# A change to a kernel

A Trainium2 kernel in Tile. Each change is traced through the code before it is run; then its result is given, and at the end why.

## The inputs

From the reference program:

~~~python
D_MODEL = 1024
BATCH = 1
SEQ = 128
DEPTH = 1
DEC_BATCH = 1
DEC_SEQ = 512
PAST_LEN = 128
GRID_W = 64
D_HYENA = 1024
N_HEADS = 16
HEAD_DIM = 64
D_ATTN = N_HEADS * HEAD_DIM
WIN_ROWS_MAX = 8
WIN_COLS = 16
FILTER_EMB = 33
FILTER_BANDS = (FILTER_EMB - 1) // 2
FILTER_HIDDEN = 64
DECAY_TARGET = 1e-2
FAST_DECAY_PCT = 0.3
SLOW_DECAY_PCT = 1.5
MIN_DECAY = math.log(DECAY_TARGET) / SLOW_DECAY_PCT
MAX_DECAY = math.log(DECAY_TARGET) / FAST_DECAY_PCT
DECAY_SHIFT = 0.05
LN_EPS = 1e-5
ALPHA = (2.0 * DEPTH) ** 0.25
BETA = (8.0 * DEPTH) ** -0.25
D_IN = 4 * D_HYENA + 4 * D_ATTN + 2 * D_MODEL
NEG_INF = -1e30
kernel_name = "hyena_natten_gated_deepnorm_step"
_drawn_inputs = setup_inputs
def setup_inputs(seed: int = 0) -> dict:
    key = jax.random.key(seed)
    ks = jax.random.split(key, 24)
    def nrm(k, shape, s):
        return jax.random.normal(k, shape, jnp.float32) * s
    return {
        "x_prompt": nrm(ks[0], (BATCH, SEQ, D_MODEL), 1.0),
        "x_sample": nrm(ks[1], (DEC_BATCH, DEC_SEQ, D_MODEL), 1.0),
        "c": nrm(ks[2], (DEC_BATCH, D_MODEL), 1.0),
        "cache_k": nrm(ks[3], (DEC_BATCH, DEPTH, PAST_LEN, N_HEADS, HEAD_DIM), 1.0),
        "cache_v": nrm(ks[4], (DEC_BATCH, DEPTH, PAST_LEN, N_HEADS, HEAD_DIM), 1.0),
        "c_ctx": nrm(ks[5], (D_MODEL,), 1.0),
        "w_ada": nrm(ks[6], (DEPTH, D_MODEL, 3 * D_MODEL), 0.5 * D_MODEL ** -0.5),
        "b_ada": nrm(ks[7], (DEPTH, 3 * D_MODEL), 0.02),
        "w_in": nrm(ks[8], (DEPTH, D_MODEL, D_IN), D_MODEL ** -0.5),
        "conv_w": nrm(ks[9], (DEPTH, 3, 3 * D_HYENA), 0.5),
        "conv_b": nrm(ks[10], (DEPTH, 3 * D_HYENA), 0.02),
        "filt_w1": nrm(ks[11], (DEPTH, FILTER_EMB, FILTER_HIDDEN), FILTER_EMB ** -0.5),
        "filt_b1": nrm(ks[12], (DEPTH, FILTER_HIDDEN), 0.1),
        "filt_w2": nrm(ks[13], (DEPTH, FILTER_HIDDEN, FILTER_HIDDEN), FILTER_HIDDEN ** -0.5),
        "filt_b2": nrm(ks[14], (DEPTH, FILTER_HIDDEN), 0.1),
        "filt_w3": nrm(ks[15], (DEPTH, FILTER_HIDDEN, 2 * D_HYENA), 0.1 * FILTER_HIDDEN ** -0.5),
        "filt_freq": 1.0 + nrm(ks[16], (DEPTH, 2, FILTER_HIDDEN), 0.1),
        "hyena_d": nrm(ks[17], (DEPTH, D_HYENA), 0.5),
        "rpb": nrm(ks[18], (DEPTH, N_HEADS, 2 * WIN_ROWS_MAX - 1, 2 * WIN_COLS - 1), 0.1),
        "w_bh": nrm(ks[19], (DEPTH, D_HYENA, D_MODEL), BETA * D_HYENA ** -0.5),
        "w_ba": nrm(ks[20], (DEPTH, D_ATTN, D_MODEL), BETA * D_ATTN ** -0.5),
        "w_out": nrm(ks[21], (DEPTH, D_MODEL, D_MODEL), BETA * D_MODEL ** -0.5),
        "ln_g": 1.0 + nrm(ks[22], (DEPTH, D_MODEL), 0.01),
        "ln_b": nrm(ks[23], (DEPTH, D_MODEL), 0.01),
    }
def setup_inputs(seed=0):
    import zlib
    import numpy as np
    out = dict(_drawn_inputs(seed))
    spreads = {}
    factors = {'c': 2.863,
     'cache_k': 8.0,
     'cache_v': 8.0,
     'conv_w': 3.017,
     'conv_b': 8.0,
     'filt_w1': 4.364,
     'filt_b1': 8.0,
     'filt_w2': 4.569,
     'filt_b2': 8.0,
     'filt_w3': 4.2,
     'filt_freq': 8.0,
     'hyena_d': 4.01,
     'rpb': 8.0,
     'w_bh': 3.058,
     'w_ba': 4.928,
     'w_out': 2.879,
     'ln_g': 5.65,
     'ln_b': 5.817}
    for name, (base, spread) in spreads.items():
        noise = np.random.default_rng([zlib.crc32(name.encode()), seed]).standard_normal(out[name].shape)
        drawn = base * np.exp(spread * noise) if base else spread * noise
        out[name] = __import__('jax').numpy.asarray(drawn.astype(out[name].dtype))
    for name, factor in factors.items():
        out[name] = (out[name] * factor).astype(out[name].dtype)
    return out
~~~

## The kernel

This version passes the check below. Parts that the changes do not touch are left out, as marked.

~~~python
import math
from contextlib import ExitStack
import numpy as np
import concourse.bass as bass
import concourse.tile as tile
from concourse import mybir
from concourse._compat import with_exitstack
F32 = mybir.dt.float32
F32R = mybir.dt.float32r
AF = mybir.ActivationFunctionType
ALU = mybir.AluOpType
PSUM = bass.MemoryType.PSUM
D = 1024
LP = 128
LS = 512
NK = 8
NT = 640
# ... lines 18 to 27 left out
T_Q, T_K, T_V, T_GA, T_MH, T_MA, T_BH, T_BA, T_WO = 32, 40, 48, 56, 64, 72, 80, 88, 96
# ... lines 29 to 37 left out
def tile_hyena_natten_step(ctx: ExitStack, tc: tile.TileContext, a, o):
    nc = tc.nc
    P = 128
    def f(ap):
        return ap.bitcast(F32)
# ... lines 43 to 46 left out
    pinned = [True]
    last = []
    def load_to(dst, src):
        ins = nc.sync.dma_start(dst, src)
        last[:] = [ins]
        if pinned[0]:
            tc.keep_in_program_order(ins)
    def weave(main, side, n_main, n_side):
        done, taken = 0, 0
        for _ in main:
            done += 1
            while taken * n_main < done * n_side:
                if next(side, StopIteration) is StopIteration:
                    break
                taken += 1
        for _ in side:
            pass
    def now(gen):
        while True:
            try:
                next(gen)
# ... lines 68 to 70 left out
    const = left.enter_context(tc.tile_pool(name="const", bufs=1))
    wp = left.enter_context(tc.tile_pool(name="wp", bufs=2))
    yhp = left.enter_context(tc.tile_pool(name="yhp", bufs=1))
    hp = right.enter_context(tc.tile_pool(name="hp", bufs=1, side="right"))
# ... lines 75 to 83 left out
    def row(pool, tag, name, dt=F32, bufs=NK + 1, n=NT):
        return pool.tile([P, NT + 4 if tag == "yh" else NT], dt, tag=tag, bufs=bufs, name=name)[:, :n]
    out = {"x0": {}}
    dram = ctx.enter_context(tc.tile_pool(name="dram", bufs=1, space=bass.MemoryType.DRAM))
    yh_d, ya_d, mh_d, ma_d, yu_d = (dram.tile([NK, P, NT], F32, tag=t, name=t) for t in ("yh_d", "ya_d", "mh_d", "ma_d", "yu_d"))
    v_d = dram.tile([4, P, 1280], F32, tag="v_d", name="v_d")
    tok_d = dram.tile([16, P, NT], F32, tag="tok_d", name="tok_d")
    def load_pack(i):
        pack = const.tile([P, sum(n for _, n in PACKS[i])], F32, tag=f"pack{i}", name=f"pack{i}")
        load_to(pack[:], a[f"pack{i}"])
# ... lines 94 to 99 left out
    bss = const.tile([P, 2, NK], F32, tag="bss", name="bss")
    class Rows:
        def __init__(self, tag, name):
            self.most = hp.tile([P, NK - 2, NT], F32R, tag=tag, name=name)
# ... lines 104 to 110 left out
    st = const.tile([P, NK, 32], F32, tag="st", name="st")
    early, raws, banks = {}, {}, {}
    def wraw(i):
        raws[i] = wp.tile([P, 1024], F32, tag="raw", name=f"raw{i}")
        load_to(raws[i][:], a["wall"][i])
    def wtile(i, eng=None, dst=None, width=P):
        if i in early:
            return early.pop(i)
        if i not in raws:
            wraw(i)
        if dst is None:
            wh = wp.tile([P, 1024], F32R, tag="wh", name=f"wh{i}")
            wl = wp.tile([P, 1024], F32R, tag="wl", bufs=3, name=f"wl{i}")
            dst = [wh[:]], [wl[:]]
        raw, n = raws.pop(i), 1024 // len(dst[0])
        if eng == "dma":
            (wh,), (wl,) = dst
            nc.scalar.activation(wl, raw[:], AF.Copy, scale=-1.0)
            nc.gpsimd.dma_start(wl, a["wall"][i], accum_op=ALU.add)
            nc.scalar.activation(wh, raw[:], AF.Copy)
        else:
            for j, (wh, wl) in enumerate(zip(*dst)):
                split(wh, wl, raw[:, n * j : n * j + n], eng)
        return [[w[c // n][:, c % n : c % n + width] for c in range(0, 1024, width)] for w in dst]
# ... lines 135 to 138 left out
    def bank(i, ps_pair=None):
        return ps_pair or [acc(f"mm{i}_{hf}") for hf in range(2)]
    def accumulate(ps, w, k, xh, xl, lead=(0, 1, 2)):
        passes = (w[0], xh), (w[0], xl), (w[1], xh)
        for i in lead:
            wt, x = passes[i]
            for hf in range(2):
                nc.tensor.matmul(
                    ps[hf][:, :HALF], wt[k], x[:, hf * HALF : (hf + 1) * HALF],
                    start=(i == 0 and k == 0), stop=(i == lead[2] and k == NK - 1), skip_group_check=True,
                )
    def proj(i, xh=None, xl=None, eng=None, dst=None):
        if i in banks:
            return banks.pop(i)
        w = wtile(i, eng, dst)
        ps = bank(i)
        for k in range(NK):
            accumulate(ps, w, k, xh[k] if xh else hH[:, k], xl[k] if xl else hL[:, k])
            if k < NK - 1:
# ... lines 158 to 165 left out
    def temp(tag, name, bufs=1):
# ... lines 167 to 192 left out
    def hidden_layers():
        hf1 = temp("u", "hf1", 4)[:64]
        yield from sin_layer(64, out["fs1"], out["fw1"][:33], out["zemb"], hf1)
        hf2 = temp("minus", "hf2")[:]
        yield from sin_layer(P, out["fs2"], out["fw2"][:64], hf1, hf2)
# ... lines 198 to 200 left out
    def ada(ch, ps, raw):
        load_to(raw, a["wada"][ch])
        for t in range(2):
            for j in range(4):
                kt = 4 * t + j
                nc.tensor.matmul(
                    ps[32 * j : 32 * j + 32, :], st[:, kt, :], raw[:, P * kt : P * kt + P],
                    start=(t == 0), stop=(t == 1), skip_group_check=True, tile_position=(0, 32 * j),
                )
    def prologue():
# ... lines 211 to 216 left out
        def work(items, ps):
            for item in items.split():
                if item[0] == "w":
                    for _ in range(int(item[1:])):
                        nc.tensor.matmul(ps[:, 256:], hid[:, :P], hid[:, :256], start=True, stop=True, skip_group_check=True)
                else:
                    i, j = int(item[0]), int(item[1])
                    accumulate(banks[i], early[i], j, hH[:, j], hL[:, j], lead=(0, 1, 2) if j < 1 else (0, 2, 1))
        def begin(i, dst=None, ps_pair=None):
            early[i] = wtile(i, dst=dst)
            banks[i] = bank(i, ps_pair)
        def step(n):
            for _ in range(n):
                next(filt, None)
        th0 = const.tile([P, 2 * NK], F32, tag="th0", name="th0")
# ... lines 232 to 238 left out
        nc.vector.tensor_copy(bss[:, 0], out["bss"][:, :NK])
        nc.vector.tensor_scalar_add(bss[:, 1], out["bss"][:, NK:], 1.0)
        for k in range(NK):
# ... lines 242 to 246 left out
            row_ = hwa.tile([P, 2 * P], F32, tag="fb", bufs=2, name=f"row{k}")
            nc.scalar.activation(row_[:], psa[:, : 2 * P], AF.Copy)
            step(layers[k][0])
            xt = row(yhp, "yh", f"xt{k}")
            load_to(xt[:], a["xT"][:, k])
            if k == 0:
                load_pack(1)
                out["zemb"] = temp("u", "zemb", 4)[:33]
                load_to(out["zemb"], a["zemb"])
# ... lines 256 to 281 left out
            elif k == 1:
                w1 = [row(yhp, "yh", f"w1_{i}", F32R)[:, :512] for i in range(4)]
                begin(1, (w1[:2], w1[2:]), (aux("mm1lo"), aux("mm1hi")))
            elif k == 7:
                w9 = hw.tile([P, 2, 1024], F32R, tag="X", name="w9")
                early[9] = wtile(9, dst=([w9[:, 0]], [w9[:, 1]]))
                load_filter(0)
                out["dft"] = hw.tile([P, 2560], F32, tag="F", name="draw")
                for i in range(2):
                    load_to(out["dft"][:, i * 1280 : i * 1280 + 1280], a["dft"][:, i * 1280 : i * 1280 + 1280])
# ... lines 292 to 298 left out
    def dft_consts():
        raw = out["dft"]
        for i in range(4):
            cs = slice(i * 640, i * 640 + 640)
            for ins in split(dftH[:].rearrange("p a b c d -> p (a b c d)")[:, cs], dftL[:].rearrange("p a b c d -> p (a b c d)")[:, cs], raw[:, cs]):
# ... lines 304 to 310 left out
    def load_decay(q, cls):
        pre[q, cls] = hwa.tile([P, 256], F32, tag="dec", bufs=2, name=f"dec{q}_{cls}")
        load_to(pre[q, cls][:], a["decay"][:, q, cls])
    def load_filter(q):
        pre[q] = hwa.tile([P, 512], F32, tag="sd", bufs=2, name=f"w3_{q}")
        load_to(pre[q][:], a["fw3"][:, q])
        load_decay(q, 0)
        load_decay(q, 2)
    def filter_spectrum(q):
# ... lines 320 to 336 left out
        def src(cls):
            ps = aux(f"fl{q}_{cls}")
# ... lines 339 to 344 left out
            sd = hwa.tile([P, 2, 256], F32, tag="fb", bufs=2, name=f"sd{q}_{cls}")
            nc.vector.tensor_tensor(sd[:], two(ps[:]), dec[:].unsqueeze(1).to_broadcast([P, 2, 256]), op=ALU.mult)
            sh = hw.tile([P, 2, 256], F32R, tag="shl", bufs=4, name=f"sh{q}_{cls}")
            sl = hw.tile([P, 2, 256], F32R, tag="shl", bufs=4, name=f"sl{q}_{cls}")
# ... lines 349 to 393 left out
    for i in range(2):
# ... lines 395 to 398 left out
        zss.append(zs)
# ... lines 400 to 408 left out
    def conv_tile(i, dst):
        lo, hi = yield from proj(i, eng="dma")
# ... lines 411 to 425 left out
    def gate_tile(i, dst, eng=None):
        ps = yield from proj(i, eng=eng)
# ... lines 428 to 430 left out
    def quarter_head(q):
        us = []
        out[f"u{q}"] = us
        for i in range(2):
# ... lines 435 to 437 left out
            yield from conv_tile(n, u)
            yield
            yield from conv_tile(8 + n, x1)
            nc.vector.tensor_tensor(u[:, :NG], u[:, :NG], x1[:, :NG], op=ALU.mult)
            us.append(u)
            yield
    half_done = set()
    def gate_conv(n):
        if n in half_done:
            y = row(yhp, "yh", f"yu{n}")
            product_in_blocks(y, out["x0"].pop(n), out[f"u{n // 2}"][n % 2])
            nc.gpsimd.dma_start(yu_d[n], y)
        half_done.add(n)
    def quarter_tail(q):
        for i in range(2):
            n = 2 * q + i
            out["x0"][n] = row(yhp, "yh", f"x0_{n}", n=NG + 1)
            yield from conv_tile(16 + n, out["x0"][n])
            gate_conv(n)
            yield
    def long_conv(q):
        us, F, ident = out[f"u{q}"], out[f"F{q}"], out["ident"]
        def src(cls):
            ps = aux(f"ut{q}_{cls}")
# ... lines 462 to 464 left out
            uh = hw.tile([P, 256], F32R, tag="uhl", bufs=4, name=f"uh{q}_{cls}")
            ul = hw.tile([P, 256], F32R, tag="uhl", bufs=4, name=f"ul{q}_{cls}")
# ... lines 467 to 509 left out
    def long_conv_back(q):
# ... lines 511 to 529 left out
        for g, rs_ in enumerate(((0, 2), (1, 3), (4,))):
            pb = aux(f"yb{q}_{g}")
            dst = ye[:, 2 * g : 2 * g + 2] if g < 2 else yp[:]
            for i, r in enumerate(rs_):
                s = pq[:, r : r + 6 : 5] if r < 4 else R[:, 4:10:5]
                ph = hw.tile([P, 2, 256], F32R, tag="shl", bufs=4, name=f"ph{q}_{r}")
                pl = hw.tile([P, 2, 256], F32R, tag="shl", bufs=4, name=f"pl{q}_{r}")
# ... lines 537 to 563 left out
    def values(m, home=None):
        w = [wtile(T_V + 2 * m + i, "dma", width=256) for i in range(2)]
        ps = [acc(f"v{m}_{i}") for i in range(2)]
        def passes(k):
            wh, wl = w[k // 4][0][k % 4], w[k // 4][1][k % 4]
            return ((hH, wh, k == 0, False), (hL, wh, False, False), (hH, wl, False, k == NK - 1))
# ... lines 570 to 587 left out
        if home is None:
            v = out[f"v{m}"] = slot(m, "v", f"v{m}")
            for c, p in ((0, parts[0]), (512, parts[1]), (1024, pe[:, :256])):
                nc.scalar.activation(v[:, c : c + p.shape[-1]], p, AF.Copy)
        else:
            for i, p in enumerate(parts):
                v = hwa.tile([P, NG + 1], F32, tag="cv", bufs=2, name=f"v{m}_{i}")
# ... lines 595 to 604 left out
    def reload_values(m):
        out[f"v{m}"] = slot(m, "v", f"v{m}")
        load_to(out[f"v{m}"][:], v_d[m])
    N_VALUES = 11
    N_CONV, N_BACK = 10, 9
    SUMS = ("t2", "t3", "t1", "t4")
    def token_sums(r):
# ... lines 612 to 616 left out
        a_, b_ = (two(row(yhp, "yh", f"ts{r}{i}")) for i in range(2))
        def keep(name, t):
            at_ = 4 * SUMS.index(name) + 2 * r
            hi, lo = (row(yhp, "yh", f"{name}{r}{i}", F32R) for i in range(2))
            split(two(hi), two(lo), t)
            for i, x in enumerate((hi, lo)):
                nc.gpsimd.dma_start(tok_d[at_ + i], f(x))
# ... lines 624 to 628 left out
        keep("t1", b_)
# ... lines 630 to 643 left out
    def braid(x, y):
        gens = [x, y]
        while gens:
            for g in list(gens):
                if next(g, StopIteration) is StopIteration:
# ... lines 649 to 651 left out
    def chain(*gens):
        for g in gens:
            yield from g
    with tc.manual_schedule(engines={mybir.EngineType.PE, mybir.EngineType.DVE, mybir.EngineType.Activation}):
        prologue()
    tc.keep_in_program_order(last[0])
    head = quarter_head(0)
    next(head)
    dft_consts()
    weave(head, filter_spectrum(0), 2 + NK, N_FILTER)
    pinned[0] = False
    sums = chain(token_sums(0), token_sums(1))
    def along(main, side, every):
        for i, _ in enumerate(main):
            if i % every == 0:
                next(side, None)
            yield
    for q in range(3):
        weave(along(chain(quarter_head(q + 1), quarter_tail(q), values((2, 3, 1)[q], v_d)), sums, 6),
              chain(long_conv(q), braid(long_conv_back(q), filter_spectrum(q + 1))), 6 * NK + N_VALUES, N_CONV + N_BACK + N_FILTER)
    ident = out["ident"]
    def rows(h):
        return slice(64 * h, 64 * h + 64)
    def blk(b, n):
        return slice(LP + 64 * b, LP + 64 * (b + n))
    PS_ = slice(PC, PC + LP)
    SLOT = dict(q=NT, ql=NT, k=896, kl=896, v=5 * 256)
    def slot(j, tag, name, dt=F32):
        pool = out["slots_l" if j % 2 == 0 else "slots_q" if tag[0] == "q" else "slots_r"]
        return pool.tile([P, SLOT[tag]], dt, tag=tag, name=name)
    def whole(t):
        return t
    def heads_of(t):
        return two(t)[:, :, :P]
    def at_once(fn):
        fn()
    def q_half(j, hf, src, then=at_once):
        if f"q{j}" not in out:
            out[f"q{j}"], out[f"ql{j}"] = [slot(j, t, f"{t}{j}", F32R) for t in ("q", "ql")]
        q, ql = out[f"q{j}"], out[f"ql{j}"]
        parts = (
            ((slice(256, 576), slice(0, HALF)),) if hf else
            ((slice(0, 128), slice(0, 128)), (slice(128, 256), slice(192, 320)), (slice(576, NT), B7))
        )
        for cs, ss in parts:
            nc.scalar.activation(q[:, cs], src[:, ss], AF.Copy, scale=0.125)
        def lows():
            for cs, ss in parts:
                nc.vector.scalar_tensor_tensor(ql[:, cs], src[:, ss], 0.125, f(q[:, cs]), op0=ALU.mult, op1=ALU.subtract)
        then(lows)
    def queries(j):
        for hf, p in enumerate((yield from proj(T_Q + j, eng="dma"))):
            q_half(j, hf, p[:, :HALF])
        yield
    def cached_keys(j):
        raw = out[f"ck{j}"] = const.tile([P, 196], F32, tag="pack1", name=f"ck{j}")[:, :P]
        load_to(raw, a["ck"][j])
    def k_half(j, hf, src, sign=1.0, then=at_once):
        if f"k{j}" not in out:
            out[f"k{j}"], out[f"kl{j}"] = [slot(j, t, f"{t}{j}", F32R) for t in ("k", "kl")]
        k, kl = out[f"k{j}"], out[f"kl{j}"]
        parts = (
            ((slice(128, 192), whole, src[:, :64]), (slice(320, 832), heads_of, two(src[:, 64:HALF]))) if hf else
            ((slice(704, 768), whole, src[:, B7]), (slice(0, 128), whole, src[:, B01]), (KP, whole, src[:, PS_]))
        )
        for cs, shape, x in parts:
            nc.scalar.activation(shape(k[:, cs]), x, AF.Copy, scale=sign)
        if not hf:
            kp = const.tile([P, P], F32, tag="kp", name=f"kp{j}")[:]
            nc.scalar.activation(kp, src[:, PS_], AF.Copy, scale=sign)
            nc.sync.dma_start(o["new_kT"][j], kp)
            raw = out[f"ck{j}"]
            nc.scalar.activation(heads_of(k[:, 192:704]), raw.unsqueeze(1).to_broadcast([P, 2, P]), AF.Copy)
        def lows():
            for cs, shape, x in parts:
                nc.vector.scalar_tensor_tensor(shape(kl[:, cs]), x, sign, f(shape(k[:, cs])), op0=ALU.mult, op1=ALU.subtract)
            if not hf:
                for cs in (slice(192, 320), slice(448, 576)):
                    nc.vector.tensor_tensor(kl[:, cs], raw, f(k[:, cs]), op=ALU.subtract)
        then(lows)
    def keys(j):
        cached_keys(j)
        for hf, p in enumerate((yield from proj(T_K + j, eng="dma"))):
            k_half(j, hf, p[:, :HALF])
        yield
# ... lines 737 to 779 stand in the diff
                edges[b, h] = at.tile([P, 384], F32, tag=f"edge{b}{h}", name=f"edge{b}{h}")
                nc.gpsimd.memset(edges[b, h][:, c : c + 64], 0.0)
        yield
    at = sp = tp = None
    queue, time = [], [0]
    spare = []
    def scratch():
        for t in (hH, hL):
            for k in range(2):
                load_to(f(t[:, k, HALF:]), f(t[:, 2 + k, :HALF]))
        for tag in ("hHp", "hLp"):
            t = hp.tile([P, 2, NT], F32, tag=tag, name=f"spare_{tag}")
            spare.extend(t[:, k, c] for k in range(2) for c in CS)
    def later(fn, n=1):
        queue.append((time[0] + n, fn))
    def tick():
        time[0] += 1
        due = [fn for t, fn in queue if t <= time[0]]
        queue[:] = [x for x in queue if x[0] > time[0]]
        for fn in due:
            fn()
    def drain():
        while queue:
            tick()
    tok = {t: [[], []] for t in SUMS}
    def bias_tile(hd):
        tm = at.tile([P, 1024], F32, tag="tm", bufs=4, name=f"tm{hd}")
        load_to(tm[:], a["bias"][hd])
        return tm
    def score(dst, j, qs, ks):
        q, ql, k, kl = (out[f"{t}{j}"] for t in ("q", "ql", "k", "kl"))
        for i, (x, y) in enumerate(((q, k), (ql, k), (q, kl))):
            for h in range(2):
                nc.tensor.matmul(dst[h], x[rows(h), qs], y[rows(h), ks], start=i == 0, stop=i == 2, skip_group_check=True)
    def scores(j, b, s):
        lo, hi = KWIN[b]
        score([t[:, : hi - lo] for t in s], j, blk(2 * b, 2), slice(lo, hi))
    LIVE = (slice(64, 384), slice(0, 384), slice(0, 384), slice(0, 320))
    def probs(ns, ss):
        sm = at.tile([P, 3, 6], F32, tag="sm", bufs=3, name=f"sm{ns[0]}")
        todo = []
        for i, n in enumerate(ns):
            j, b = divmod(n, 4)
            lo, hi = TWIN[b]
            ps = [
                edges[b, h] if b in (0, 3) else at.tile([P, 384], F32, tag="p", bufs=4, name=f"p{j}_{h}_{b}") for h in range(2)
            ]
            head[j][b] = ps
            todo += [(ps[h][:, LIVE[b]], ss[n][h][:, : hi - lo], head[j]["tm"][h][:, lo:hi], 2 * i + h) for h in range(2)]
        j, b = divmod(ns[0], 4)
        pp = at.tile([P, 2, P], F32, tag="pp", bufs=2, name=f"pp{j}") if b == 0 else None
        head[j].setdefault("pp", pp)
        def reduced(part):
            def run():
                for pv, s_, t_, c in part:
                    nc.vector.tensor_tensor_reduce(
                        pv, s_, t_, -1.0, 3.0e38, ALU.add, ALU.min, accum_out=sm[:, 0, c : c + 1]
                    )
            return run
        def powers(part):
            def run():
                for pv, _, _, c in part:
                    nc.scalar.activation(
                        pv, pv, AF.Exp, scale=-1.0, bias=sm[:, 0, c : c + 1], accum_out=sm[:, 1, c : c + 1]
                    )
            return run
        def prompt(stage):
            def run():
                for h in range(2):
                    s_, c = ss[ns[0]][h][:, 384:512], 4 + h
                    if stage == 0:
                        nc.vector.tensor_reduce(sm[:, 0, c : c + 1], s_, axis=mybir.AxisListType.X, op=ALU.max, negate=True)
                    else:
                        nc.scalar.activation(
                            pp[:, h], s_, AF.Exp, scale=1.0, bias=sm[:, 0, c : c + 1], accum_out=sm[:, 1, c : c + 1]
                        )
            return run
        def scaled():
            n = 6 if b == 0 else 4
            nc.vector.reciprocal(sm[:, 2, :n], sm[:, 1, :n])
            for pv, _, _, c in todo:
# ... lines 861 to 877 left out
    def transposed(j, b, ps, pp, delay):
# ... lines 879 to 881 left out
        for h in range(2):
            pt = aux(f"pt{j}_{h}_{b}")
            for i, (_, c) in enumerate(CHUNKS[b]):
# ... lines 885 to 887 left out
            ptS = at.tile([P, 512], F32, tag="pts", bufs=4, name=f"pts{j}_{h}_{b}")
            copied(ptS, pt, 384 if pp is None else 512)
            res.append(ptS)
        return res
    def pvm(dst, lhs, rhs, start, stop):
        nc.tensor.matmul(dst, lhs, rhs, start=start, stop=stop, skip_group_check=True)
    head = {}
    def block_scores(n, s):
        j, b = divmod(n, 4)
        if b == 0:
            cv = at.tile([P, P], F32, tag="cacheV", bufs=2, name=f"cv{j}")
            load_to(cv[:], a["cv"][:, j * P : j * P + P])
            head[j] = dict(cv=cv, tm=biases.pop(j))
            score([t[:, 384:512] for t in s], j, slice(0, LP), KP)
        scores(j, b, s)
    def val(j, t, h):
        c = 256 * t + P * (j % 2) + 64 * h
        return out[f"v{j // 2}"][:, c : c + 64]
    def gated(j, o_, *spans):
        def run():
            yo = tp.tile([P, P], F32, tag="yo", bufs=3, name=f"yo{j}")
            c0 = 0
            for cols in spans:
                n = cols.stop - cols.start
                nc.vector.tensor_tensor(yo[:, c0 : c0 + n], out[f"sg{j}"][:, cols], o_[:, c0 : c0 + n], op=ALU.mult)
                (nc.scalar if j == 7 else nc.sync).dma_start(ya_d[j][:, cols], yo[:, c0 : c0 + n])
                c0 += n
        later(run, 3)
    def block_values(n, o_):
        j, b = divmod(n, 4)
        for i, (t, _) in enumerate(CHUNKS[b]):
            for h in range(2):
                lhs = head[j]["cv"][:, rows(h)] if t is None else val(j, t, h)
                pvm(o_[rows(h)], lhs, head[j]["t", b][h][:, i * P : i * P + P], i == 0, i == 2)
        gated(j, o_, *((slice(192 + P * b, 320 + P * b),) if b < 3 else (slice(576, NT), B7)))
    def prompt_values(j, o_):
        for h in range(2):
            pvm(o_[rows(h)], val(j, 0, h), head[j]["t", 2][h][:, 384:], True, True)
        gated(j, o_, PS_)
    def tiled(i):
        ns = [n for n in (2 * i, 2 * i + 1) if n < 4 * NK]
        ss = {n: [aux(f"s{n}_{h}") for h in range(2)] for n in ns} or {0: [aux(f"ov{i}_{h}") for h in range(2)]}
        spare = [t[:, 384:] for n, pair in ss.items() if n % 4 or not ns for t in pair]
        for n in ns:
            block_scores(n, ss[n])
        for n in (2 * i - 4, 2 * i - 3):
            if n >= 0:
                block_values(n, spare.pop(0))
        j, b = divmod(2 * i - 4, 4)
        if b == 2 and j >= 0:
            if not spare:
                spare.append(aux(f"op{j}")[:, 384:])
            prompt_values(j, spare.pop(0))
            del head[j]
        if ns:
            probs(ns, ss)
            if ns[0] % 4 == 0 and ns[0] // 4 + 1 < NK:
                biases[ns[0] // 4 + 1] = [bias_tile(2 * (ns[0] // 4) + 2 + h) for h in range(2)]
    def turned(i):
        for n in (2 * i - 2, 2 * i - 1):
            j, b = divmod(n, 4)
            st_ = head[j]
            st_["t", b] = transposed(j, b, st_[b], st_["pp"] if b == 2 else None, 1 + n % 2)
    def attend(j):
        for i in range(2 * j, 2 * j + 2 if j < 7 else 2 * j + 4):
            tiled(i)
            yield
            if 0 < i < 17:
                turned(i)
                yield
    N_ATT = 4
    def gate_a(j):
        out[f"sg{j}"] = sg = at.tile([P, NT], F32, tag="sg", bufs=2, name=f"sg{j}")
        yield from gate_tile(T_GA + j, sg[:], "dma")
        yield
    def operand(name):
        if name in tok:
            return lambda i, k: tok[name][i][k // 2][:, HALF * (k % 2) : HALF * (k % 2) + HALF]
        i0, j = int(name[1]) - 1, int(name[2]) - 1
        if name == "b11":
            return lambda i, k: (hH, hL)[i][:, k % 2, CS[k // 2]]
        return lambda i, k: (hH, hL)[i][:, 4 * i0 + k, CS[j]]
    ORDER = ("b11", "t2", "t3", "t1", "b21", "t4", "b22")
    RING = ("wl", "wl", "wh", "wl", "wh")
# ... lines 972 to 986 stand in the diff
        nc.gpsimd.dma_start(s2, wall[i1][:, :512], accum_op=ALU.add)
        nc.gpsimd.dma_start(s3, wall[i1][:, 512:], accum_op=ALU.add)
        sums_[p] = [a11, None, s2, s3, a12, a22, None]
    def sum1(p):
        s_ = sums_[p]
        s_[1] = s_[6] = sp.tile([P, 512], F32, tag="s", bufs=3, name=f"s1_{p}")[:]
        nc.vector.tensor_tensor(s_[1], s_[2], s_[5], op=ALU.add)
    def sum6(p):
        s_ = sums_[p]
        nc.vector.tensor_tensor(s_[6], s_[4], s_[6], op=ALU.add)
    def high(g):
        if g < 7 * len(pairs):
            tag = RING[g % 5]
            made[g] = wp.tile([P, 2, 512], F32R, tag=tag, bufs=2 if tag == "wh" else 3, name=f"wb{g}")
            nc.scalar.activation(made[g][:, 0], sums_[g // 7][g % 7], AF.Copy)
    def low(g):
        if g < 7 * len(pairs):
            nc.vector.tensor_tensor(made[g][:, 1], sums_[g // 7][g % 7], f(made[g][:, 0]), op=ALU.subtract)
    def ring(name, *ids):
        n = rings[name] = rings.get(name, -1) + 1
        return spare[ids[n % len(ids)]]
    def new_c():
        return ring("c", 1, 2, 3, 4)
    def pair_tile(p, use):
        ps = {}
        def post(j, dst):
            if j == 0:
                ps["u"] = ring("u", 0)
                nc.scalar.activation(ps["u"], dst, AF.Copy)
            elif j == 1:
                nc.vector.tensor_tensor(ps["u"], ps["u"], dst, op=ALU.subtract)
            elif j == 4:
                use(0, 0, dst)
            else:
                c = ps["c"] = ps["c"] if j == 3 else new_c()
                nc.vector.tensor_tensor(c, dst, c if j == 3 else ps["u"], op=ALU.add)
                if j != 2:
                    later(lambda: use(*{3: (1, 1), 5: (1, 0), 6: (0, 1)}[j], c))
        for j in range(7):
            g = 7 * p + j
            if j < 4:
                ps["xyvz"[j]] = acc(f"sp{p}_{j}")[:, :HALF]
            dst, x = ps["xyvzxvz"[j]], operand(ORDER[j])
            for k in range(4):
                wh, wl = (made[g][:, i, P * k : P * k + P] for i in range(2))
                for i, (wk, xi) in enumerate(((wh, 0), (wh, 1), (wl, 0))):
                    nc.tensor.matmul(
                        dst, wk, x(xi, k), start=j < 4 and k == 0 and i == 0, stop=k == 3 and i == 2, skip_group_check=True,
                    )
                if k == 1:
                    tick()
                    t = g + AHEAD + 1
                    if t < 7 * len(pairs) and t % 7 in (1, 6):
                        (sum1 if t % 7 == 1 else sum6)(t // 7)
                    for t in (g + AHEAD - 1, g + AHEAD) if g == 0 else (g + AHEAD,):
                        high(t)
                        if t < AHEAD:
                            low(t)
                    yield
            tick()
            low(g + AHEAD)
            later(lambda j=j, dst=dst: post(j, dst))
            if j == 3:
                load_pair(p + 2)
            yield
    def queries_keys(p, j):
        cached_keys(j)
        return pair_tile(p, lambda i, hf, src: k_half(j, hf, src, -1.0, later) if i else q_half(j, hf, src, later))
    def gates_a(p, j):
        def use(i, hf, src):
            if f"sg{j + i}" not in out:
                out[f"sg{j + i}"] = at.tile([P, NT], F32, tag="sg", bufs=2, name=f"sg{j + i}")
            sg = out[f"sg{j + i}"][:, CS[hf]]
            nc.scalar.activation(sg, src, AF.Tanh, scale=0.5)
            later(lambda: gate(sg, src, SIGN[i]))
        return pair_tile(p, use)
    def mix(p, m):
        dst, n0 = mh_d if m < 4 else ma_d, 2 * (m % 4)
        def use(i, hf, src):
            th = new_c() if hf == i == 0 else src
            nc.scalar.activation(th, src, AF.Tanh, scale=0.5 * SIGN[i])
            nc.scalar.dma_start(dst[n0 + i][:, CS[hf]], th)
        return pair_tile(p, use)
    def gates_h(p, m):
        yu = {}
        def fetch(i, hf):
            yu[i, hf] = ring("yu", 6, 7, 8)
            load_to(yu[i, hf], yu_d[2 * m + i][:, CS[hf]])
        def use(i, hf, src):
            th, y = spare[5], new_c() if hf == i == 0 else src
            nc.scalar.activation(th, src, AF.Tanh, scale=0.5)
            def rest():
                nc.vector.scalar_tensor_tensor(y, th, SIGN[i], src, op0=ALU.add, op1=ALU.mult)
                nc.vector.tensor_tensor(y, y, yu[i, hf], op=ALU.mult)
                nc.gpsimd.dma_start(yh_d[2 * m + i][:, CS[hf]], y)
                if (i, hf) == (1, 1):
                    fetch(0, 1)
            later(rest)
        for i, hf in ((1, 1), (0, 0), (1, 0)):
            fetch(i, hf)
        return pair_tile(p, use)
    N_PAIR = 14
    HEADS = ("h0 m0", "q2 h1 m1", "q3 m2 a2", "q4 h2 m3", "q5 m4 a4", "q6 h3 m5", "q7 a6", "m6 m7")
    MAKE = dict(a=gates_a, h=gates_h, q=queries_keys, m=mix)
    def tiles_of(item):
        n = int(item[1:])
        return {
            "a": (T_GA + n, T_GA + n + 1), "h": (24 + 2 * n, 25 + 2 * n), "q": (T_Q + n, T_K + n),
            "m": ((T_MH if n < 4 else T_MA) + 2 * (n % 4), (T_MH if n < 4 else T_MA) + 2 * (n % 4) + 1),
        }[item[0]]
# ... lines 1097 to 1102 stand in the diff
        return row(yhp, "yh", f"yhs{i}", F32R)[:] if i < 13 else row(tp, "tr", f"yhs{i}", F32R, 4)[:]
    yhH, yhL, yraw = [], [], {}
    def yh_raw(n):
        if n not in (4, 5):
            if n % 2 == 0:
                out["stage"] = slot(0, "v", f"yhraw{n}")
            yraw[n] = out["stage"][:, NT * (n % 2) : NT * (n % 2) + NT]
        else:
            yraw[n] = slot(1, ("q", "ql")[n % 2], f"yhraw{n}")[:]
        load_to(yraw[n], yh_d[n])
    def yh_split(n):
        yhH.append(yh_home(2 * n))
# ... lines 1115 to 1127 stand in the diff
            for _ in mains(j):
                done += 1
                while taken * n_main < done * n_side:
                    if next(side, StopIteration) is StopIteration:
                        break
                    taken += 1
            for _ in side:
                drain()
        drain()
    ac.close()
    pinned[0] = True
    for n in range(2):
        yh_raw(n)
        yh_split(n)
    wraw(T_BH)
    yh_raw(2)
    yh_raw(3)
    wraw(T_BH + 1)
    for n in range(4, 6):
        yh_raw(n)
    for n in range(2, NK):
        yh_split(n)
        if n in (3, 4):
            yh_raw(n + 3)
    mp = tail.enter_context(tc.tile_pool(name="mp", bufs=1, side="right"))
    lp = left.enter_context(tc.tile_pool(name="lp", bufs=1))
    yaHs, yaLs = (Rows(t, f"ya_{t}") for t in ("hH", "hL"))
    yaH, yaL = ([t[:, n] for n in range(NK)] for t in (yaHs, yaLs))
    gbc = lp.tile([P, 2, D], F32, tag="gbc", name="gbc")
    def gate_rows():
        for k in range(NK):
            raw = slot(k % 2, "v", f"gate{k}")[:, :D]
            load_to(raw, a["wgate"][k])
            yield
            for c in range(2):
                s_ = st[:, k, c : c + 1]
                if k == 0:
                    ins = nc.vector.tensor_scalar_mul(gbc[:, c], raw, s_)
                else:
                    ins = nc.vector.scalar_tensor_tensor(gbc[:, c], raw, s_, gbc[:, c], op0=ALU.mult, op1=ALU.add)
                if c == 0:
                    tc.keep_in_program_order(ins)
    wo = {}
    def wo_row(t, i, n):
        return lp.tile([P, D], F32R, tag=f"{t}{i}", name=f"{t}{i}_{n}")[:]
    def out_weight(k):
        raw = wp.tile([P, D], F32, tag="raw", name=f"wo{k}")
        load_to(raw[:], a["wall"][T_WO + k])
        if k < 4:
            wh, wl = (wo_row(t, k, T_WO + k) for t in ("woh", "wol"))
        else:
            if k < 6:
                wh = slot(k - 4, "v", f"woh{k}", F32R)[:, :D]
            else:
                wh = wp.tile([P, D], F32R, tag="wh", name=f"woh{k}")[:]
            if k == 5:
                wl = wp.tile([P, D], F32R, tag="raw", name="wol5")[:]
            else:
                wl = wp.tile([P, D], F32R, tag="wl", bufs=3, name=f"wol{k}")[:]
        wo[k] = wh, wl
        split(wh, wl, raw[:])
    def mixed(src, n, tag, bufs):
        th = row(mp, tag, f"{tag}{n}", bufs=bufs)
        load_to(th[:], src[n])
        return th
    side = gate_rows()
    mhs = []
    for n in range(NK):
        ps = now(proj(T_BH + n, yhH, yhL, dst=[[wo_row(t, 0, T_BH + n)] for t in ("woh", "wol")] if n == 2 else None))
        wraw(T_BH + n + 2)
        th = mixed(mh_d, n, "mh", NK)
        mhs.append(th)
        for p, cs in zip(ps, CS):
            gate(th[:, cs], p)
        raw = slot(1, ("q", "ql")[n % 2], f"yaraw{n}")
        load_to(raw[:], ya_d[n])
        split(yaH[n], yaL[n], raw[:])
        next(side, None)
    mH, mL = yhH, yhL
    eps = lp.tile([P, 1], F32, tag="eps", name="eps")
    nc.gpsimd.memset(eps[:], LN_EPS)
    def gate_bias():
        quarter = lp.tile([P, 1], F32R, tag="quarter", name="quarter")
        nc.scalar.activation(quarter[:], eps[:], AF.Copy, scale=0.0, bias=0.25)
        b0 = wp.tile([P, D], F32, tag="raw", name="b0")
        load_to(b0[:], a["rows"][0:1].to_broadcast([P, D]))
# ... lines 1214 to 1216 left out
                gt = out["slots_r"].tile([P, 2, 384], F32R, tag="kl" if (c0 // 384 + c) % 2 else "k", name="gt")
# ... lines 1218 to 1223 left out
    for n in range(NK):
        ps = now(proj(T_BA + n, yaH, yaL))
        if n < NK - 2:
# ... lines 1227 to 1232 left out
        next(side, None)
# ... lines 1234 to 1242 left out
    def out_tile(t, split_cols):
        c0 = PC if t == 0 else SC + (t - 1) * P
        if split_cols:
            po = [aux(f"out{t}_{i}") for i in range(len(split_cols))]
            parts = [[(po[i][:, : n], c, n)] for i, (c, n) in enumerate(split_cols)]
        else:
            parts = [[(acc(f"out{t}_{hf}")[:], hf * 512, 512) for hf in range(2)]]
# ... lines 1250 to 1261 left out
    def norm_tile(t, ps, last):
        x = fin.tile([P, D], F32, tag="x", bufs=2, name=f"x{t}")
        load_to(x[:], a["xB"][t])
# ... lines 1265 to 1293 left out
    for i in range(2):
        load_to(bc[:, i], a["rows"][i + 1 : i + 2].to_broadcast([P, D]))
# ... lines 1296 to 1298 left out
def _host_constants():
    f32 = np.float32
    zs, decs = [], []
    for L in (LS, LP):
# ... lines 1303 to 1312 left out
        else:
            zs.append(z)
            decs.append(dec)
# ... lines 1316 to 1342 left out
def _layout(inp):
# ... lines 1344 to 1350 left out
    wall = np.concatenate(
# ... lines 1352 to 1377 left out
    out = dict(
# ... lines 1379 to 1382 left out
        wall=wall, convw=convw, hyd=g["hyena_d"][0].reshape(8, 128).T,
# ... lines 1384 to 1388 left out
def _packed(arrays):
    for i, parts in enumerate(PACKS):
        pack, c0 = np.zeros((128, sum(n for _, n in parts)), np.float32), 0
        for name, n in parts:
            v = arrays.pop(name)
# ... lines 1394 to 1398 left out
def kernel(**inputs):
    import concourse.bacc as _bacc
    from concourse.bass_utils import run_bass_kernel_spmd as _run
# ... lines 1402 to 1414 left out
~~~

## The check

Each version is built for the chip and then run in the instruction-level simulator with its race detector on. The run must end, and the outputs must be finite and agree with the reference within bounds. A version can fail by a data race, a semaphore race, a deadlock, NaN or inf, wrong values, a read of memory that it has not written, or a refusal by the build. The simulator fills memory that was never written with NaN and refuses most reads of bytes that still belong to an earlier tile. Tile gives a tile its slot at its first write; tiles of one tag take their slots in the order in which the code first writes them, while other ready work may be reordered; a deadlock over slots is found when the kernel is built.

## Change 1, to the kernel above

~~~diff
--- before.py
+++ after.py
@@ -737,43 +737,43 @@
     def hand_over():
         yield from quarter_tail(3)
         hwa_stack.close()
+        load_sums(0, SUMS[:3])
         out["slots_l"] = left.enter_context(tc.tile_pool(name="slots_l", bufs=1))
         out["slots_q"] = left.enter_context(tc.tile_pool(name="slots_q", bufs=1))
         yield from chain(values(0), queries(0), keys(0))
         out["slots_r"] = left.enter_context(tc.tile_pool(name="slots_r", bufs=1))
-        yield from chain(queries(1), keys(1))
-        reload_values(1)
+        yield from queries(1)
         wraw(T_GA)
         wraw(T_GA + 1)
-        load_pair(0)
+        yield from keys(1)
+        early[T_GA] = wtile(T_GA, "dma")
+    def first_gates():
+        early[T_GA + 1] = wtile(T_GA + 1)
         yield from gate_a(0)
-        load_pair(1)
         for g in range(AHEAD - 1):
             if g == 1:
                 sum1(0)
             high(g)
             low(g)
         yield from gate_a(1)
-        scratch()
     tail = ctx.enter_context(ExitStack())
     ac = ctx.enter_context(ExitStack())
     edges, biases = {}, {}
+    homes = []
+    def load_sums(r, names):
+        for name in names:
+            for i in range(2):
+                pool, tag, bufs = homes.pop(0) if r else (yhp, "yh", NK + 1)
+                t = row(pool, tag, f"{name}_{r}{i}", F32R, bufs)
+                tok[name][i].append(t)
+                load_to(f(t), tok_d[4 * SUMS.index(name) + 2 * r + i])
     def attention_setup():
         nonlocal at, sp, tp
         hy.close()
         sp = ac.enter_context(tc.tile_pool(name="sp", bufs=1, side="right"))
         tp = left.enter_context(tc.tile_pool(name="tp", bufs=1))
-        homes = iter([(tp, "tr", 4)] * 4 + [(sp, "tr", 3)] * 3 + [(yhp, "yh", NK + 1)])
+        homes[:] = [(sp, "tr", 3)] * 3 + [(tp, "tr", 4)] * 4 + [(yhp, "yh", NK + 1)]
         at = ac.enter_context(tc.tile_pool(name="at", bufs=1, side="right"))
-        for name in SUMS:
-            if name == "t1":
-                biases[0] = [bias_tile(h) for h in range(2)]
-            for r in range(2):
-                for i in range(2):
-                    pool, tag, bufs = (yhp, "yh", NK + 1) if r == 0 else next(homes)
-                    t = row(pool, tag, f"{name}_{r}{i}", F32R, bufs)
-                    tok[name][i].append(t)
-                    load_to(f(t), tok_d[4 * SUMS.index(name) + 2 * r + i])
         spare.append(sp.tile([P, HALF], F32, tag="yu", name="yu")[:])
         for b, c in ((0, 0), (3, 320)):
             for h in range(2):
@@ -972,15 +972,19 @@
     SIGN = (1.0, -1.0)
     AHEAD = 4
     made, sums_, rings = {}, {}, {}
+    def load_a(p):
+        raws["a", p] = wp.tile([P, 1024], F32, tag="raw", name=f"ra{p}")
+        load_to(raws["a", p][:], a["wall"][pairs[p][0]])
     def load_pair(p):
-        if p >= len(pairs):
-            return
+        if p < len(pairs):
+            load_a(p)
+            load_b(p)
+    def load_b(p):
         i0, i1 = pairs[p]
         wall = a["wall"]
-        ra = wp.tile([P, 1024], F32, tag="raw", name=f"ra{p}")
+        ra = raws.pop(("a", p))
         rb = sp.tile([P, 1024], F32, tag="rb", bufs=2, name=f"rb{p}")
         s2 = sp.tile([P, 512], F32, tag="s", bufs=3, name=f"s2_{p}")[:]
-        load_to(ra[:], wall[i0])
         load_to(rb[:], wall[i1])
         load_to(s2, wall[i0][:, :512])
         a11, a12, s3, a22 = (r[:, 512 * h : 512 * h + 512] for r in (ra, rb) for h in range(2))
@@ -1097,6 +1101,17 @@
     items = [item for h in HEADS for item in h.split()]
     pairs = [tiles_of(item) for item in items]
     weave(hand_over(), chain(long_conv(3), long_conv_back(3), attention_setup()), 4 * NK + N_VALUES, N_CONV + N_BACK + 1)
+    raws["a", 0] = slot(1, "v", "ra0")
+    load_to(raws["a", 0][:, :1024], a["wall"][pairs[0][0]])
+    load_b(0)
+    load_sums(1, SUMS[:2])
+    biases[0] = [bias_tile(h) for h in range(2)]
+    load_sums(1, SUMS[2:3])
+    load_sums(0, SUMS[3:])
+    load_sums(1, SUMS[3:])
+    pinned[0] = True
+    load_pair(1)
+    pinned[0] = False
     def yh_home(i):
         if i < 4:
             return slot(0, ("q", "ql", "k", "kl")[i], f"yhs{i}", F32R)[:, :NT]
@@ -1115,13 +1130,16 @@
         yhL.append(yh_home(2 * n + 1))
         split(yhH[n], yhL[n], yraw[n])
     def mains(j):
-        if j in (3, 5):
+        if j in (1, 3, 5):
             reload_values((j + 1) // 2)
         p = sum(len(h.split()) for h in HEADS[:j])
         for item in HEADS[j].split():
             yield from MAKE[item[0]](p, int(item[1:]))
             p += 1
     with tc.manual_schedule(engines={mybir.EngineType.PE, mybir.EngineType.DVE, mybir.EngineType.Activation}):
+        for _ in first_gates():
+            pass
+        scratch()
         for j in range(8):
             side, n_main, n_side = attend(j), N_PAIR * len(HEADS[j].split()), N_ATT if j < 7 else N_ATT + 3
             done = taken = 0
~~~

### Trace

1. Hunks in order.
- Hunk 1: `hand_over` gains `load_sums(0, SUMS[:3])` (six "yh" tiles), loses `reload_values(1)`, `load_pair(0)`, `load_pair(1)` and `scratch()`, and ends with `early[T_GA] = wtile(T_GA, "dma")`. New `first_gates` holds `early[T_GA + 1]`, `gate_a(0)`, the `high`/`low` loop and `gate_a(1)`. `homes` becomes a list with sp first, then tp. Tags: raw, wh, wl, yh, tr, tm, sg.
- Hunk 2: `load_pair` splits into `load_a` (tag raw) and `load_b` (tags rb, s).
- Hunk 3: after the weave, `ra0` goes into `slot(1, "v")`, then `load_b(0)`, the remaining sums, the biases and a pinned `load_pair(1)`.
- Hunk 4: `reload_values(1)` moves to `mains(1)`; `first_gates` and `scratch()` run inside `manual_schedule`.

2. Names at trace time. `load_sums`, `tok` and `SUMS` are looked up when `hand_over` runs in the weave, after all are defined. `load_sums(0, ...)` uses `yhp`, open from the start. `at`, `sp`, `tp` and `homes` are set by `attention_setup`, which `weave` drains with `for _ in side` before hunk 3 starts. `raws` takes tuple keys `("a", p)`; `wtile` looks up integers, so the two do not collide.

3. Order of `tok[name][i]`. `operand` indexes `tok[name][i][k // 2]`, so r=0 must be appended first. t2, t3, t1 get r=0 in `hand_over` and r=1 in hunk 3. t4 gets `load_sums(0, SUMS[3:])` before `load_sums(1, SUMS[3:])`. The r=1 calls pop `homes` 4 + 2 + 2 = 8 times, and the list has 3 + 4 + 1 = 8 entries: sp takes t2_10, t2_11, t3_10; tp takes t3_11, t1_10, t1_11, t4_10; yh takes t4_11. Each tag holds as many tiles as its `bufs`. The writers of `tok_d` are the `keep` DMAs driven by `sums` in the q loop, all traced before `hand_over`.

4. Tag "yh", nine slots. Can six tiles loaded earlier starve `long_conv_back(3)`? After `quarter_tail(3)`, x0_6 and x0_7 are live, which makes 8 with the six. `gate_conv(6)` then needs yu6, the ninth slot; it consumes x0_6 and leaves by DMA. yu7 takes a freed slot, and x0_7 and yu7 free in turn. t4_00, t4_01 and t4_11 bring the held total to 9. If the side reaches `gate_conv` first, the count is lower. Any other yh use inside `long_conv_back` is in lines left out.

5. Tag "raw", two slots. Order of first writes: raw33 (`queries(1)`), raw56, raw57, raw41 (`keys(1)`, through `wtile` and `wraw`), ra1. raw33 is read at once by the two copies in `wtile`. raw56 and raw57 then fill both slots. raw41 needs a third, so one of raw56 or raw57 must be released first. raw56 is read only in `early[T_GA] = wtile(T_GA, "dma")`, traced after `keys(1)`. raw57 is read only in `first_gates`. Before the change, `keys(1)` came ahead of both `wraw` calls and this dependence did not exist.

6. What releases raw56? Its readers are `activation(wl, raw[:], ...)` and `activation(wh, raw[:], AF.Copy)`, writing wl56 and wh56. Writes to tag "wh" in code order: wh33, wh41, wh56. Writes to tag "wl": wl33, wl41, wl56. The check states that tiles of one tag are first written in the order the code writes them. The first write of wl41 is `nc.scalar.activation(wl, raw[:], AF.Copy, scale=-1.0)` reading raw41. So wl56 waits on wl41's first write, wl41 waits on raw41's load, raw41 waits on a raw slot, and raw56's slot waits on the reads that write wl56 and wh56. The cycle is closed through raw56.

7. Could raw57 free the slot instead? Its reader is `split(wh, wl, ...)` in `wtile(T_GA + 1)`, writing wh57 and wl57. Both come after wh41 and wl41 in tag order, so this route joins the same cycle. Free wh or wl slots do not help, because the order rule binds and not the slot count.

8. Is raw41 loaded earlier by a prefetch, which would break the cycle? Lines 158 to 165 of `proj` and `split` are left out. The printed `wtile` loads a missing tile on demand with `if i not in raws: wraw(i)`, and the printed prefetches are explicit `wraw` calls for T_GA and T_BH; none names T_K + 1. `early` and `banks` hold only prologue entries 0, 1 and 9 at this point. On the printed lines raw41 is allocated fourth, after raw56 and raw57.

9. Does the tail show the same shape safely? There `wraw(T_BH)` and `wraw(T_BH + 1)` are consumed in order by `proj(T_BH + n)`, and `wraw(T_BH + n + 2)` follows the consumer of tile n. No tile is requested between a prefetch and its reader. `keys(1)` is inserted exactly in that gap.

10. Pool side of the cycle. `pinned[0]` is False during the weave, so the scheduler may reorder loads across tags, but raw56, raw57 and raw41 share one tag and keep their order. Reordering cannot move raw41 ahead.

11. `ra0` in `slot(1, "v")`. The tile is [128, 1280] F32 in `slots_r`, and columns 0 to 1023 are loaded. `load_b` slices `r[:, 512*h : 512*h + 512]` for h = 0, 1, so only written bytes are read. a11 is read by `high(0)` and `low(0)` in `first_gates`. a12 is read at g=4 and by `sum6(0)` when t = g + 5 = 6, at g=1, inside `mains(0)`. `reload_values(1)` in `mains(1)` then takes the single slot. v1 is first read by `block_values` for j=2 (n=8, i=6, `attend(3)`), well after the load.

12. Tags wh and wl in `first_gates`. With wh56 and wh57 holding both wh slots, `gate_a(0)` frees wh56 before `high(2)` (RING[2] = "wh"). For wl, wl56 is freed, wl57 is held, and `high(0)` and `high(1)` make three. `gate_a(1)` frees wl57 for `high(3)`. These counts fit, but they lie behind the cycle of step 6.

13. `scratch()` still follows `gate_a(1)`, the last plain reader of the hH and hL halves it overwrites, and `spare` keeps index 0 from `attention_setup`. ra1 would take raw56's slot once that tile was released. The biases use two of four tm slots.

14. Weighing. Names, indices, the `tok` order and the `ra0` slot all close. The one fault is the slot cycle on tag "raw": raw41 waits on raw56 or raw57, whose readers write wh and wl tiles ordered after wh41 and wl41, which read raw41. It holds on every schedule under the stated first-write order and would be found at build. The remaining doubt is a prefetch of T_K + 1 in the omitted part of `proj`. The forecast is a deadlock.

Verdict before the run: it deadlocks (chance of passing: 22 in 100).

### Result

The version deadlocked.

~~~text
DeadlockException: Deadlock detected!
Tile spare_hLp_4485 (needed by I-4487, InstDMACopy from kernel.py::50) is waiting for a slot of tag 'hLp' of pool 'hp' (bufs=1); all of that tag's slots are held by hLp_88.
Tile v2_6088 (needed by I-6089, InstDMACopy from kernel.py::50) is waiting for a slot of tag 'v' of pool 'slots_l' (bufs=1); all of that tag's slots are held by v0_3903.
Tile raw41_4233 (needed by I-4234, InstDMACopy from kernel.py::50) is waiting for a slot of tag 'raw' of pool 'wp' (bufs=2); all of that tag's slots are held by raw56_4227, raw57_4229.
Tile v1_4873 (needed by I-4874, InstDMACopy from kernel.py::50) is waiting for a slot of tag 'v' of pool 'slots_r' (bufs=1); all of that tag's slots are held by ra0_4313.
Tile tm4_4927 (needed by I-4928, InstDMACopy from kernel.py::50) is waiting for a slot of tag 'tm' of pool 'at' (bufs=4); all of that tag's slots are held by tm0_4329, tm1_4331, tm2_4529, tm3_4531.
Tile ck3_5487 (needed by I-5488, InstDMACopy from kernel.py::50) is waiting for a slot of tag 'pack1' of pool 'const' (bufs=1); all of that tag's slots are held by ck2_4875.
Tile cv2_5503 (needed by I-5504, InstDMACopy from kernel.py::50) is waiting for a slot of tag 'cacheV' of pool 'at' (bufs=2); all of that tag's slots are held by cv0_4505, cv1_4891.
If the tiles on a line above must be live at the same time, raise bufs= for their tag or give some of them another tag.
  line 1424, in kernel: with tile.TileContext(nc, schedule_with_timeline_sim=True) as tc:
~~~

## Trying a fix

Steps 5 to 7 found this fault. The message's raw41_4233 waits for tag 'raw' (bufs=2), held by raw56_4227 and raw57_4229, whose readers write tiles ordered behind wh41 and wl41. A repair must leave raw41 one slot; deferring only `wraw(T_GA + 1)` keeps the early load of raw56.

~~~diff
--- before.py
+++ after.py
@@ -745,6 +745,6 @@
         yield from queries(1)
         wraw(T_GA)
+        yield from keys(1)
         wraw(T_GA + 1)
-        yield from keys(1)
         early[T_GA] = wtile(T_GA, "dma")
     def first_gates():
~~~

The order on tag raw becomes raw33, raw56, raw41, raw57, ra1. Raw41 takes the slot that raw33 leaves, its two copies free that slot for raw57, and raw56 frees the other for ra1. The numbers of live wh and wl tiles still fit. The other lines of the message lie downstream of the stalled gates. A race or a wrong value behind the deadlock, from the moved sums or `ra0`, remains possible, but a pass is more likely. Chance of passing: 77 in 100.

The patched version passed the check.

The run bears out the fault on tag raw and shows no second fault; the patched version was not run on a chip. The patch cures the fault for the check. It gives up one overlap: raw57 is requested after `keys(1)` instead of ahead of it, while raw56 keeps its early request. Placing `wraw(T_K + 1)` ahead of both gate requests would be another place to mend.

## Why change 1 failed

The deciding rule comes from the check's description: tiles of one tag are first written in the order in which the code writes them. The message prints the holders of the slots but not the edge through tags wh and wl that closes the cycle.

In the original kernel `keys(1)` ran before both `wraw` calls, so its tile stood ahead of both gate tiles in the order of tag raw.

On a chip. The build stops while the instructions are being ordered, so no program exists and nothing reaches a chip.

The trace in hindsight. Step 6 decided it, with steps 5 and 7.

Step 8 is false in one detail: "`early` and `banks` hold only prologue entries 0, 1 and 9 at this point". By then `banks.pop(i)` and `early.pop(i)` have likely removed all the `banks` entries and entry 9 in `quarter_head(0)`; the prologue also fills entry 8. Neither holds 41, so the conclusion stands.

Step 9's "No tile is requested between a prefetch and its reader" is too strong: `wraw(T_BH + n + 2)` is called before tile T_BH + n + 1 is read. What holds in that loop is that no more than two raw tiles await a reader.

Step 11's "a12 is read at g=4" mixes two counters: 4 is the argument of `high(4)` and `low(4)`, which `pair_tile` calls at its own g=0. Both reads, and that of `sum6(0)` at g=1, still fall inside `mains(0)`, so its conclusion stands.

Step 8 rested on left-out lines of `proj`; the message settles that no earlier prefetch of tile 41 exists. Step 4 rested on left-out lines of `long_conv_back`. The patched version keeps the lines of steps 3, 4 and 11 to 13, and the check passed with them.

To carry over. When prefetches are moved ahead of a consumer that loads into the same tag, count the live tiles against bufs at that load. Then check whether the readers that would free a slot depend in any way on the waiting load. Here they did so by writing tiles of another tag that come, in code order, after tiles made from that load.
